# A change to a kernel

A Trainium2 kernel in raw Bass. Each change is traced through the code before it is run; then its result is given, and at the end why.

## The inputs

From the reference program:

~~~python
D_MODEL = 1024
BATCH = 1
SEQ = 256
DEPTH = 2
HEAD_DIM = 64
ROPE_THETA = 10000.0
EPS = 1e-6
SWA_WIDTH = D_MODEL // 2
SWA_Q_HEADS = SWA_WIDTH // HEAD_DIM
SWA_KV_HEADS = SWA_Q_HEADS // 4
SWA_GROUP = SWA_Q_HEADS // SWA_KV_HEADS
WINDOW = 128
BLOCK = 128
DIFF_V_DIM = 2 * HEAD_DIM
DIFF_WIDTH = D_MODEL - SWA_WIDTH
DIFF_HEADS = DIFF_WIDTH // DIFF_V_DIM
MIX_WIDTH = SWA_WIDTH + DIFF_WIDTH
COL_QA = SWA_Q_HEADS * HEAD_DIM
COL_KA = SWA_KV_HEADS * HEAD_DIM
COL_VA = SWA_KV_HEADS * HEAD_DIM
COL_QD = DIFF_HEADS * 2 * HEAD_DIM
COL_KD = DIFF_HEADS * 2 * HEAD_DIM
COL_VD = DIFF_HEADS * DIFF_V_DIM
IN_COLS = COL_QA + COL_KA + COL_VA + COL_QD + COL_KD + COL_VD
SPLITS = [COL_QA, COL_QA + COL_KA, COL_QA + COL_KA + COL_VA,
          COL_QA + COL_KA + COL_VA + COL_QD,
          COL_QA + COL_KA + COL_VA + COL_QD + COL_KD]
D_FF = 3584
N_EXPERTS = 8
TOP_K = 2
MOE_ROWS = 256
N_DENSE = (DEPTH + 1) // 2
N_MOE = DEPTH // 2
N_MOD = 6
def setup_inputs(seed: int = 0) -> dict:
    key = jax.random.key(seed)
    ks = jax.random.split(key, 24)
    f32 = jnp.float32
    nrm = lambda k, shape, s: jax.random.normal(k, shape, f32) * s
    D, F, E = D_MODEL, D_FF, N_EXPERTS
    return {
        "x": nrm(ks[0], (BATCH, SEQ, D), 1.0),
        "c": nrm(ks[1], (BATCH, D), 1.0),
        "positions": jnp.broadcast_to(jnp.arange(SEQ, dtype=jnp.int32)[None, :], (BATCH, SEQ)),
        "ada_w": nrm(ks[2], (DEPTH, D, N_MOD * D), D ** -0.5),
        "ada_b": nrm(ks[3], (DEPTH, N_MOD * D), 0.02),
        "norm_mix_g": 1.0 + nrm(ks[4], (DEPTH, D), 0.02),
        "norm_ffn_g": 1.0 + nrm(ks[5], (DEPTH, D), 0.02),
        "w_in": nrm(ks[6], (DEPTH, D, IN_COLS), D ** -0.5),
        "w_out": nrm(ks[7], (DEPTH, MIX_WIDTH, D), MIX_WIDTH ** -0.5),
        "sink": nrm(ks[8], (DEPTH, SWA_Q_HEADS), 0.5),
        "lam_q1": nrm(ks[9], (DEPTH, HEAD_DIM), 0.1),
        "lam_k1": nrm(ks[10], (DEPTH, HEAD_DIM), 0.1),
        "lam_q2": nrm(ks[11], (DEPTH, HEAD_DIM), 0.1),
        "lam_k2": nrm(ks[12], (DEPTH, HEAD_DIM), 0.1),
        "subln_g": 1.0 + nrm(ks[13], (DEPTH, DIFF_V_DIM), 0.02),
        "ffn_w_gate": nrm(ks[14], (N_DENSE, D, F), D ** -0.5),
        "ffn_w_up": nrm(ks[15], (N_DENSE, D, F), D ** -0.5),
        "ffn_w_down": nrm(ks[16], (N_DENSE, F, D), F ** -0.5),
        "router_w": nrm(ks[17], (N_MOE, D, E), D ** -0.5),
        "moe_w_gate": nrm(ks[18], (N_MOE, E, D, F), D ** -0.5),
        "moe_w_up": nrm(ks[19], (N_MOE, E, D, F), D ** -0.5),
        "moe_w_down": nrm(ks[20], (N_MOE, E, F, D), F ** -0.5),
        "final_g": 1.0 + nrm(ks[21], (D,), 0.02),
    }
def setup_inputs(seed=0):
    import zlib
    import numpy as np
    out = dict(_drawn_inputs(seed))
    spreads = {}
    factors = {'norm_mix_g': 2.72,
     'sink': 64.0,
     'lam_q1': 4.274,
     'lam_q2': 2.974,
     'subln_g': 3.343,
     'final_g': 7.581}
    for name, (base, spread) in spreads.items():
        noise = np.random.default_rng([zlib.crc32(name.encode()), seed]).standard_normal(out[name].shape)
        drawn = base * np.exp(spread * noise) if base else spread * noise
        out[name] = __import__('jax').numpy.asarray(drawn.astype(out[name].dtype))
    for name, factor in factors.items():
        out[name] = (out[name] * factor).astype(out[name].dtype)
    return out
~~~

## The kernel

This version passes the check below. Parts that the changes do not touch are left out, as marked.

~~~python
import math
from contextlib import ExitStack
import numpy as np
import concourse.bass as bass
from concourse import mybir
ALU = mybir.AluOpType
ACT = mybir.ActivationFunctionType
AX_X = mybir.AxisListType.X
F32 = mybir.dt.float32
F32R = mybir.dt.float32r
I32 = mybir.dt.int32
U32 = mybir.dt.uint32
P = 128
D = 1024
SEQ = 256
DEPTH = 2
NT = SEQ // P
KD = D // P
# ... lines 19 to 28 left out
HB = BLOCK // 2
# ... lines 30 to 39 left out
IN_CHUNKS = 5
OUT_CHUNKS = 2
# ... lines 42 to 50 stand in the diff
FF_BASE = [b + OUT_PARTS for b in OUT_BASE]
UNITS = 16
# ... lines 53 to 63 left out
def pair(i):
    return (i + 4) % 8
# ... lines 66 to 92 left out
def plan_ring():
    loads, holder, plan = [0] * RING, [None] * RING, {}
    def put(name, slot, holds):
        plan[name] = (slot, holder[slot], loads[slot] + 16)
        loads[slot] += 16
        holder[slot] = holds
    def mixer(layer, at):
        for c in range(IN_CHUNKS):
            put(("in", layer, c), (at + c) % RING, ("split", IN_BASE[layer] + 2 * c + 2))
        put(("out", layer, 0), (at + IN_CHUNKS) % RING, ("split", OUT_BASE[layer] + 2))
        for i, (of, n) in enumerate(ADA_LATER[layer]):
            put(("ada", of, n), (at + IN_CHUNKS + 1 + i) % RING, ("ada", ADA_CHUNKS * of + n + 1))
        put(("out", layer, 1), RING - 1, ("split", OUT_BASE[layer] + 4))
    for n in range(ADA_FIRST):
        put(("ada", 0, n), n % RING, ("ada", n + 1))
    mixer(0, ADA_FIRST)
    plan["dense"] = list(loads)
# ... lines 110 to 115 stand in the diff
def build(nc, x_in, c_in, positions, inv_freq, ada_w, ada_b, mix_g, ffn_g, w_in, w_out, sink,
          lam_q1, lam_k1, lam_q2, lam_k2, subln_g, w_gate, w_up, w_down,
          router_w, moe_gate, moe_up, moe_down, final_g, out):
    plan = plan_ring()
    with ExitStack() as ctx:
# ... lines 121 to 149 left out
        modrow = place("modrow", [P, 3, 512], F32, at)
# ... lines 151 to 162 left out
        PT = place("PT", [P, 2, 4, P], F32, at + 13312)
# ... lines 164 to 170 left out
        act_sb = place("act", [P, 2, HB], F32, at + 2048)
        aTh = place("actT_hi", [P, 2, 2, P], F32R, at + 4096)
        aTl = place("actT_lo", [P, 2, 2, P], F32R, at + 6144)
# ... lines 174 to 179 left out
        ident = place("ident", [P, P], F32)
        iota_row = place("iota_row", [P, P], F32)
        ones = place("ones", [P, P], F32)
        before = place("before", [P, P], F32)
# ... lines 184 to 186 left out
        c_rep = place("c_rep", [P, KD, 32], F32)
# ... lines 188 to 255 left out
        ps = ctx.enter_context(nc.psum_tensor("ps", [P, 8, 512], F32))
# ... lines 257 to 261 left out
        bias_loaded, table_ready = sem("bias_loaded"), sem("table_ready")
# ... lines 263 to 265 left out
        ada_used, mod_ready, cols_ps, cols_ready = sem("ada_used"), sem("mod_ready"), sem("cols_ps"), sem("cols_ready")
# ... lines 267 to 272 left out
        pt_ps, pt_done, o_ps, o_done = sem("pt_ps"), sem("pt_done"), sem("o_ps"), sem("o_done")
# ... lines 274 to 276 left out
        at_ps, at_hi, at_lo = sem("at_ps"), sem("at_hi"), sem("at_lo")
# ... lines 278 to 309 left out
        ] + [(lamv[:, i, :], lam.rearrange("l n -> (l n)").partition_broadcast(P))
             for i, lam in enumerate((lam_q1, lam_k1, lam_q2, lam_k2))]
# ... lines 312 to 322 left out
        moe_up_v = moe_up[0].rearrange("e (k p) n -> e p k n", p=P)
        moe_down_v = moe_down[0].rearrange("e (t j p) n -> e t p j n", p=P, j=4)
# ... lines 325 to 330 stand in the diff
        def straight_parts(kind, layer, c):
            base = IN_BASE[layer] + 2 * c + (IN_PARTS if kind == "out" else 0)
# ... lines 333 to 335 left out
            for h in range(2):
# ... lines 337 to 341 left out
                    freed = FF_BASE[0] + PARTS * (NB - 1) + 2 * i + h + 1
                else:
# ... lines 344 to 351 stand in the diff
                if holder is None:
                    return
                what, value = holder
                if what == "ada":
                    sp.wait_ge(ada_used, value)
                else:
                    sp.wait_ge(hi_done, value)
                    sp.wait_ge(lo_done, value)
            def load(name, dst, src):
                slot, holder, _ = plan[name]
                free(holder)
                sp.dma_start(dst, src).then_inc(w_loaded[slot], 16)
            def ada(chunks):
                for layer, n in chunks:
                    slot = plan[("ada", layer, n)][0]
                    load(("ada", layer, n), W[:, slot, :].rearrange("p (k n) -> p k n", k=2),
                         ada_v[layer, n // 4, n % 4])
            def columns_in(layer):
                for c in range(IN_CHUNKS):
                    n = 512 if c < IN_CHUNKS - 1 else 256
                    slot = plan[("in", layer, c)][0]
                    load(("in", layer, c), W[:, slot, 0:KD * n].rearrange("p (k n) -> p k n", k=KD),
                         in_v[layer, :, :, 512 * c:512 * c + n])
            def columns_out(layer, c):
                slot = plan[("out", layer, c)][0]
# ... lines 377 to 383 left out
            def dense():
                gate_v, up_v, down_v = dense_v
                with sp.Fori(0, NB) as j:
                    for c in range(2):
                        value = j * PARTS + (FF_BASE[0] - PARTS + 2 * c + 2)
                        sp.wait_ge(hi_done, value)
                        sp.wait_ge(lo_done, value)
                        dst = W[:, c, :].rearrange("p (k g n) -> p k g n", k=4, g=2)
                        for g, view in enumerate((gate_v, up_v)):
                            src = view[0, bass.ds(j, 1), :, 4 * c:4 * c + 4, :]
                            sp.dma_start(dst[:, :, g, :], src.rearrange("b p k n -> p (b k) n")).then_inc(
                                w_loaded[c], 16)
                    value = j * PARTS + FF_BASE[0]
                    sp.wait_ge(hi_done, value)
                    sp.wait_ge(lo_done, value)
# ... lines 399 to 401 left out
            def load_gate_up(e, n, p):
# ... lines 403 to 405 left out
                for g, view in enumerate((moe_gate_v, moe_up_v)):
                    src = view[bass.ds(e, 1), :, k:k + per, 1024 * n:1024 * n + WIDE[n]]
                    sp.dma_start(dst[:, :, g, :], src.rearrange("a p k n -> p (a k) n")).then_inc(
                        m_loaded[RAW_OF[p]], 16)
            def load_down(e, t, r):
                dst = raw[r][:].rearrange("p (j n) -> p j n", n=D)
                for h in range(2):
                    src = moe_down_v[bass.ds(e, 1), t, :, 2 * h:2 * h + 2, :]
                    sp.dma_start(dst[:, 2 * h:2 * h + 2, :], src.rearrange("a p j n -> p (a j) n")).then_inc(
                        m_loaded[r], 16)
            def store_y(s):
                sp.wait_ge(y_ready, s + 1)
                sp.dma_start(y_rows[bass.ds(s, 1)].rearrange("a p n -> p (a n)"), ysb[:]).then_inc(y_stored, 16)
            def first_free(r):
                if r < 2:
                    sp.wait_ge(ada_used, 2 * ADA_CHUNKS)
                elif r == 2:
                    sp.wait_ge(hi_done, OUT_BASE[1] + 4)
                    sp.wait_ge(lo_done, OUT_BASE[1] + 4)
                elif r == 4:
                    sp.wait_ge(parts_used, OUT_BASE[1] + 2)
                else:
                    sp.wait_ge(parts_used, IN_BASE[1] + IN_PARTS)
            def slot(s, e, before, first=False):
                def room(p):
# ... lines 431 to 433 left out
                    else:
                        sp.wait_ge(m_used, value)
                for n in range(NPH):
# ... lines 437 to 439 left out
                    if n == 1:
                        sp.wait_ge(rows_put, 16 * 2 * NT)
                        if not first:
                            sp.wait_ge(turned_ps, s)
                        sp.dma_start(xs_rows[:], x_rows[bass.ds(s + 1, 1)].rearrange("a p n -> p (a n)")).then_inc(
                            rows_in, 16)
                    for d, p in enumerate(DOWN_AT[n]):
# ... lines 447 to 455 left out
            def last_down(slots, e):
                sp.wait_ge(m_used, slots * CHUNKS + (16 - CHUNKS))
                load_down(e, 6, 0)
            for dst, src in row_loads:
# ... lines 460 to 467 stand in the diff
                slot(s + 1, s + 1, s)
            sp.wait_ge(table_ready, 1)
            with sp.Fori(0, MAX_OVER) as o:
                used = sp.value_load(table[0:1, 1, bass.ds(o, 1)], min_val=0, max_val=1)
                with sp.If(used > 0):
                    prior = sp.value_load(table[0:1, 0, bass.ds(o, 1)], min_val=0, max_val=N_EXP - 1)
                    e = sp.value_load(table[0:1, 0, bass.ds(o + 1, 1)], min_val=0, max_val=N_EXP - 1)
                    slot(o + N_EXP, e, prior)
            extra = sp.value_load(table[0:1, 1, MAX_OVER:MAX_OVER + 1], min_val=0, max_val=MAX_OVER)
            final = sp.value_load(table[0:1, 0, bass.ds(extra, 1)], min_val=0, max_val=N_EXP - 1)
            last_down(extra + N_EXP, final)
            for i, t in enumerate(tiles_of(2 * DEPTH)):
                sp.wait_ge(out_ready, i + 1)
                sp.dma_start(out[0, t * P:t * P + P, :], xn[:, t, :]).then_inc(out_written, 16)
            sp.wait_ge(out_written, 16 * NT)
        @block.gpsimd
        def _(pool):
            pool.memset(ident[:], 0.0).then_inc(setup_done, 1)
# ... lines 486 to 489 left out
            pool.affine_select(out=ident[:], in_=ident[:], compare_op=ALU.not_equal, fill=1.0, base=0,
# ... lines 491 to 504 left out
            def spread_gate(layer, which):
                r, done = 1 + which, (gate_mix, gate_ff)[which]
                pool.wait_ge(mod_ready, 3 * layer + r + 1)
                for h in range(2):
                    g = 2 * which + h
                    for j in range(4):
                        pool.dma_start(gate[32 * j:32 * j + 32, which, 512 * h:512 * h + 512],
                                       modrow[32 * g:32 * g + 32, r, :]).then_inc(done, 16)
# ... lines 513 to 538 left out
        def _(act):
            for t in range(NT):
                act.dma_start(x[:, t, :], x_in[0, t * P:t * P + P, :]).then_inc(x_loaded, 16)
            for dst, src in bias_loads(0, slice(0, 1)):
                act.dma_start(dst, src).then_inc(bias_loaded, 16)
# ... lines 544 to 547 left out
            def high(q, wslot, hslot, off, n, loaded, freed):
# ... lines 549 to 551 left out
                act.activation(halves(hslot)[0][:, off:off + n], W[:, wslot, off:off + n],
                               ACT.Copy).then_inc(hi_done, 1)
# ... lines 554 to 556 left out
            def square(n):
                done, first, step = ((x_loaded, 16 * NT, 0), (x_mixed, 3, 1), (x_ffn, 2, 2), (x_mixed, 7, 1),
                                     (moe_done, 1, 1))[n]
                for i, t in enumerate(tiles_of(n)):
# ... lines 561 to 563 left out
            def split_transposed(n):
                for kk in range(KD // 2):
                    act.wait_ge(tr_copied, 4 * n + kk + 1)
                    act.activation(hTh[:, 2 * kk:2 * kk + 2, :],
                                   tmp[:, kk % 2, :].rearrange("p (k n) -> p k n", k=2),
                                   ACT.Copy).then_inc(tr_hi, 1)
            def attention(layer):
                for m in range(0, QK_TILES // 2, 2):
                    act.wait_ge(qkT_ps, 7 * layer + m + 1)
                    act.activation(qkT[:, 2 * m:2 * m + 2, :], ps[:, 2, :].rearrange("p (m n) -> p m n", m=2),
                                   ACT.Copy).then_inc(qkT_even, 1)
                for i in range(UNITS + 2):
                    if i % 8 == 0 and i:
                        t = i // 8 - 1
                        act.wait_ge(o_done, UNITS * layer + 8 * t + 4)
                        for h in range(N_DIFF):
# ... lines 580 to 585 stand in the diff
                        if i >= 2:
                            act.wait_ge(pt_ps, u - 1)
                        for h in range(2):
                            src = scores[:, par, h, :] if m < 4 else ps[:, 4 + 2 * par + h, 0:SEQ]
                            e = act.activation(E[:, par, h, :], src, ACT.Exp, bias=negm[:, q, h:h + 1],
                                               scale=SCALE, accum_out=sums[:, q, h:h + 1])
# ... lines 592 to 605 stand in the diff
                     b * per + (loads[i // 2] + per), b * PARTS + (base + i - 5))
            def dense():
                base, nu = FF_BASE[0], 4
                part = lambda b, i: high_part(base, plan["dense"], b, i)
                def silu(b, i):
                    if i < nu - 1:
                        act.wait_ge(gu_ps, b * (nu - 1) + (i + 1))
# ... lines 613 to 639 stand in the diff
                act.dma_start(x_rows.rearrange("s p n -> p s n"),
                              fing[:].unsqueeze(1).broadcast_to([P, N_SLOT + 1, D])).then_inc(rows_filled, 16)
# ... lines 642 to 646 left out
            def chunk_high(s, p):
# ... lines 648 to 653 left out
                act.activation(raw_hi[HIGH_OF[p]][:], raw[RAW_OF[p]][:], ACT.Copy).then_inc(m_hi, 1)
            def act_turned(f, wide):
                n = wide // P
                act.wait_ge(m_at_ps, f)
                act.activation(maTh[:, 0:n, :], ps[:, 6:8, :].rearrange("p b (j n) -> p (b j) n", n=P)[:, 0:n, :],
                               ACT.Copy).then_inc(m_at_hi, 1)
# ... lines 660 to 667 left out
            def first_input():
                for half in range(2):
# ... lines 670 to 680 left out
                    act.activation(hTh[:, ks, 0:P], xsT[:, ks, P:], ACT.Copy).then_inc(slot_hi if half else first_hi, 1)
            def input_high(n):
                act.wait_ge(xs_ready, n)
                act.activation(hTh[:, :, 0:P], xsT[:, :, P:], ACT.Copy).then_inc(slot_hi, 1)
            def slot(s, first=False):
# ... lines 686 to 720 left out
            def last_down(slots):
                act.wait_ge(m_loaded[0], slots * (32 * RAW_OF.count(0)) + 32)
                act.wait_ge(m_used, slots * CHUNKS + (18 - CHUNKS))
                act.activation(raw_hi[0][:], raw[0][:], ACT.Copy).then_inc(m_hi, 1)
                act_turned(slots * NPH, WIDE[3])
                act.wait_ge(turned_pick, 1)
                act.activation(pickT[:], ps[:, 2, 0:NT * P].rearrange("p (t n) -> p t n", t=NT),
                               ACT.Copy).then_inc(pick_copied, 1)
# ... lines 729 to 735 left out
            for layer in range(DEPTH):
# ... lines 737 to 740 left out
                for c in range(1, IN_CHUNKS):
                    straight("in", layer, c)
                    if not layer and c == 1:
                        for dst, src in bias_loads(0, slice(1, 3)):
                            act.dma_start(dst, src).then_inc(bias_loaded, 16)
# ... lines 746 to 748 left out
                if not layer:
                    act.wait_ge(cols_ps, 1)
                    act.wait_ge(bias_loaded, 128)
                    for dst, src in bias_loads(1, slice(0, 1)):
                        act.dma_start(dst, src).then_inc(bias_loaded, 16)
# ... lines 754 to 756 left out
                if not layer:
                    act.wait_ge(late_loaded, 32)
                    act.activation(rwh[:], rw[:], ACT.Copy).then_inc(rw_hi, 1)
# ... lines 760 to 762 left out
                    for dst, src in bias_loads(1, slice(1, 3)):
                        act.dma_start(dst, src).then_inc(bias_loaded, 16)
# ... lines 765 to 793 left out
        def _(dve):
# ... lines 795 to 806 left out
            def setup():
# ... lines 808 to 812 left out
                for which, quarter in ((0, 0.0), (1, 0.25)):
# ... lines 814 to 821 left out
                    then(dve.tensor_scalar(arg[:, which], src, quarter * 2 * math.pi, None, ALU.add))
# ... lines 823 to 827 left out
                for i in range(2):
                    then(dve.tensor_tensor(lamv[:, 2 * i, :], lamv[:, 2 * i, :], lamv[:, 2 * i + 1, :], ALU.mult))
                    last = dve.reduce_sum(lams[:, i, :], lamv[:, 2 * i, :].rearrange("p (l n) -> p l n", l=DEPTH), AX_X)
# ... lines 831 to 833 left out
                for layer in range(DEPTH):
                    start = 0.8 - 0.6 * math.exp(-0.3 * layer)
                    dve.tensor_scalar(neglam[:, layer:layer + 1], neglam[:, layer:layer + 1], -start, None, ALU.add)
# ... lines 837 to 840 left out
            def columns():
                dve.wait_ge(vec_ps, 1)
                then(dve.tensor_copy(vcols[:], ps[:, 3, 0:40]))
                dve.tensor_copy(c_rep[:], vcols[:, 0:KD].unsqueeze(2).broadcast_to([P, KD, 32])).then_inc(vec_cols, 1)
# ... lines 845 to 851 stand in the diff
                    i = dve.tensor_copy(modc[:, layer, 2 * r:2 * r + 2, :].rearrange("p a (b i) -> p (a b) i", i=4),
                                        ps[:, bank, :].rearrange("p (i g x) -> p g i x", g=4, x=32)[:, :, :, 0])
                then(i)
                for layer, (a, b) in NEW_KINDS[n]:
                    f = 0 if a == 0 else 1
                    g = KD * (1 + 2 * f + layer)
                    i = dve.scalar_tensor_tensor(out=A[:, layer, f, :], in0=modc[:, layer, 3 * f + 1, :], scalar=1.0,
                                                 in1=vcols[:, g:g + KD], op0=ALU.add, op1=ALU.mult)
                i.then_inc(cols_ready, 1)
                dve.wait_ge(cols_ready, n + 1)
            def normalise(n):
                for i, t in enumerate(tiles_of(n)):
                    dve.wait_ge(sq_done, NT * n + i + 1)
                    dve.tensor_scalar(ms[:, t:t + 1], ssq[:, t:t + 1], 1.0 / D, EPS, ALU.mult,
                                      ALU.add).then_inc(ms_done, 1)
                for i, t in enumerate(tiles_of(n)):
# ... lines 868 to 896 left out
            def rope(layer, c, t):
# ... lines 898 to 901 left out
                bank = ps[:, (2 * c + t) % 2, :]
# ... lines 903 to 929 left out
            def maxima(layer, i):
                u, par, q, m, t = UNITS * layer + i, i % 2, i % 4, pair(i), i // 8
                dve.wait_ge(s_ps, u + 1)
                raw = ps[:, 4 + 2 * par:6 + 2 * par, 0:SEQ]
                if m < 4:
# ... lines 935 to 940 left out
                    dve.tensor_tensor(sinkm[:, q, :], sinks[:, h:h + 2], negm[:, q, :],
                                      ALU.add).then_inc(max_done, 1)
# ... lines 943 to 945 left out
            def probabilities(layer, i):
                u, par, q, m = UNITS * layer + i, i % 2, i % 4, pair(i)
# ... lines 948 to 953 left out
                else:
# ... lines 955 to 958 left out
                    dve.scalar_tensor_tensor(out=E[:, par, 0, :], in0=E[:, par, 1, :], scalar=nl[:, q:q + 1],
                                             in1=E[:, par, 0, :], op0=ALU.mult, op1=ALU.add).then_inc(probs_done, 1)
            def head_out(layer, i):
                u, par, q, m, t = UNITS * layer + i, i % 2, i % 4, pair(i), i // 8
                dve.wait_ge(o_ps, u + 1)
# ... lines 964 to 971 left out
            def attention(layer):
# ... lines 973 to 976 left out
                for i in range(UNITS + 3):
                    if i < UNITS:
                        maxima(layer, i)
                    if 1 <= i <= UNITS:
# ... lines 981 to 983 left out
                    if i % 8 == 1 and i > 1:
# ... lines 985 to 987 left out
                        dve.tensor_scalar(ms_d[:, four], ssq_d[:, four], 1.0 / P, EPS, ALU.mult,
                                          ALU.add).then_inc(dms_done, 1)
# ... lines 990 to 996 left out
                                                     in1=subgs[:, layer, :], op0=ALU.mult,
                                                     op1=ALU.mult).then_inc(mix_done, 1)
# ... lines 999 to 1006 stand in the diff
                    low_part(FF_BASE[0], 0, 1)
                for c in range(OUT_CHUNKS):
                    for t in range(NT):
# ... lines 1010 to 1015 left out
                        dve.tensor_tensor(x[:, t, cols], x[:, t, cols], tmp[:, t, :], ALU.add).then_inc(x_mixed, 1)
# ... lines 1017 to 1024 left out
            def dense():
                base, nu = FF_BASE[0], 4
                part = lambda b, i: low_part(base, b, i)
                def gated(b, i):
# ... lines 1029 to 1053 stand in the diff
                one(0, False)
                with dve.Fori(0, NB - 2) as j:
# ... lines 1056 to 1071 left out
            def slot(s, first=False):
# ... lines 1073 to 1129 left out
            def dense_out():
                dve.wait_ge(gate_ff, 8 * 16)
                for t in range(NT):
# ... lines 1133 to 1136 left out
                    for h in range(2):
                        cols = slice(512 * h, 512 * h + 512)
                        then(dve.tensor_tensor(tmp[:, h, :], ps[:, 2 * t + h, :], gate[:, 1, cols], ALU.mult))
                        dve.tensor_tensor(x[:, t, cols], x[:, t, cols], tmp[:, h, :], ALU.add).then_inc(x_ffn, 1)
            def route():
# ... lines 1142 to 1158 left out
                dve.tensor_tensor(chosen[:], oh[:, :, 0, :], oh[:, :, 1, :], ALU.add).then_inc(chosen_ready, 1)
# ... lines 1160 to 1202 left out
            def split_weights():
# ... lines 1204 to 1218 left out
                dve.tensor_tensor(pickw[:], pickw[:], pickT[:], ALU.add).then_inc(pick_last, 1)
# ... lines 1220 to 1235 left out
            for layer in range(DEPTH):
                first = [part[:-1] for part in straight_parts("in", layer, 0)]
                if not layer:
# ... lines 1239 to 1246 stand in the diff
                straight("in", layer, 1)
                for c in range(IN_CHUNKS):
# ... lines 1249 to 1251 left out
                        straight("in", layer, c + 2)
                    elif c + 2 == IN_CHUNKS:
# ... lines 1254 to 1260 stand in the diff
                dve.wait_ge(x_mixed, 4 * layer + 4)
                normalise(2 * layer + 1)
# ... lines 1263 to 1270 left out
            dve.wait_ge(gate_ff, 8 * 16 * DEPTH)
# ... lines 1272 to 1276 left out
            slot(0, True)
            with dve.Fori(0, N_EXP - 1) as s:
                slot(s + 1)
            dve.wait_ge(table_ready, 1)
            with dve.Fori(0, MAX_OVER) as o:
                used = dve.value_load(table[0:1, 1, bass.ds(o, 1)], min_val=0, max_val=1)
                with dve.If(used > 0):
                    slot(o + N_EXP)
            extra = dve.value_load(table[0:1, 1, MAX_OVER:MAX_OVER + 1], min_val=0, max_val=MAX_OVER)
            last_down(extra + N_EXP)
            last_slot()
            dve.wait_ge(late_loaded, 32)
# ... lines 1289 to 1295 stand in the diff
                if q == 0 and layer + r:
                    pe.wait_ge(mod_ready, 3 * layer + r)
# ... lines 1298 to 1309 stand in the diff
                mm.then_inc(cols_ps, 1)
            def transpose_all(n):
                for kk in range(KD // 2):
                    if kk >= 2:
                        pe.wait_ge(tr_copied, 4 * n + kk - 1)
                    for h in range(2):
                        for t in range(NT):
                            at = (2 * kk + h) * P
                            mm = pe.transpose(ps[:, 2 + kk % 2, h * SEQ + t * P:h * SEQ + t * P + P],
                                              xn[:, t, at:at + P], ident[:])
# ... lines 1320 to 1327 left out
            def project(kind, layer, c, split=None):
# ... lines 1329 to 1331 left out
                for t in range(NT):
                    if kind == "in":
# ... lines 1334 to 1336 left out
                        bank = i % 2
                    else:
                        bank = 4 + 2 * c + t
# ... lines 1340 to 1351 left out
            def attention(layer):
                pe.wait_ge(rope_done, 2 * IN_CHUNKS * (layer + 1))
                for m in range(QK_TILES // 2):
# ... lines 1355 to 1357 left out
                    for h in range(2):
                        for t in range(NT):
                            mm = pe.transpose(ps[:, 2 + m % 2, h * SEQ + t * P:h * SEQ + t * P + P],
                                              qk[:, t, (2 * m + h) * P:(2 * m + h) * P + P], ident[:])
# ... lines 1362 to 1364 left out
                for i in range(UNITS + 3):
                    if i < UNITS:
                        u, par, m, t = UNITS * layer + i, i % 2, pair(i), i // 8
                        if i >= 2:
                            pe.wait_ge(exp_done, u - 1)
                        for h in range(2):
# ... lines 1371 to 1373 left out
                                q_tile, k_tile = 2 + m, 6 + m
                            rows = slice(HEAD * h, HEAD * h + HEAD)
# ... lines 1376 to 1384 stand in the diff
                        if i >= 3:
                            pe.wait_ge(pt_done, u)
                        for n in range(4 if m < 4 else 2):
# ... lines 1388 to 1393 stand in the diff
                        if i >= 5:
                            pe.wait_ge(o_done, u - 1)
                        for h in range(2 if m < 4 else 1):
                            width = HEAD if m < 4 else P
                            col = (m // 2) * HEAD if m < 4 else P + (m - 4) * P
                            for kt in range(NT):
                                mm = pe.matmul(ps[:, par, h * width:h * width + width], PT[:, par, 2 * h + kt, :],
                                               v[:, kt, col:col + width], start=(kt == 0), stop=(kt == NT - 1))
                        mm.then_inc(o_ps, 1)
            def gate_up(i, ks, b, is_first):
# ... lines 1404 to 1406 left out
                for k in ks:
# ... lines 1408 to 1413 left out
                               k == 0, k == KD - 1)
                    if i == 3 and k % 2 == 1:
# ... lines 1416 to 1425 stand in the diff
                if 0 in ns:
                    pe.wait_ge(at_hi, b * 4 + (i + 1))
                    pe.wait_ge(at_lo, b * 4 + (i + 1))
                    if i % 2 == 0:
                        wait_part(b * PARTS + (FF_BASE[0] + 4 + half))
                for n in ns:
                    k = 2 * half + n
                    for h in range(2):
                        cols = slice(512 * h, 512 * h + 512)
                        mm = three(ps[:, 2 * t + h, :], aTh[:, i % 2, n, :], aTl[:, i % 2, n, :],
# ... lines 1436 to 1438 left out
                elif is_last and i == 2:
                    mm.then_inc(tile_ps, 1)
            def dense():
                def one(b, is_first, is_last):
# ... lines 1443 to 1460 stand in the diff
                    if k % 2 == 0:
                        pe.wait_ge(tr_lo, 4 * 5 + k // 2 + 1)
                    for i, (w, a) in enumerate(((rwh, hTh), (rwl, hTh), (rwh, hTl), (rwl, hTl))):
# ... lines 1464 to 1467 left out
                for t in range(NT):
                    mm = pe.transpose(ps[:, 6, t * N_EXP:t * N_EXP + N_EXP], lgT[:, t * P:t * P + P],
                                      ident[0:N_EXP, 0:N_EXP])
# ... lines 1471 to 1515 left out
            def slot(s, first=False):
# ... lines 1517 to 1543 left out
            def last_down(slots):
# ... lines 1545 to 1553 left out
                for i in range(4):
                    t, h = tiles_of(2 * DEPTH)[i // 2], i % 2
# ... lines 1556 to 1559 left out
            pe.transpose(ps[:, 3, 0:40], vecrows[:], ident[0:40, 0:40]).then_inc(vec_ps, 1)
            pe.wait_ge(vec_cols, 1)
            for layer in range(DEPTH):
                if not layer:
                    for n in range(ADA_FIRST):
                        ada_chunk(0, n)
                    mod_columns(0)
                    pe.wait_ge(cols_ready, 1)
                pe.wait_ge(xn_done, 4 * layer + 2)
                transpose_all(3 * layer)
                for c in range(IN_CHUNKS):
                    project("in", layer, c, 3 * layer)
# ... lines 1572 to 1583 stand in the diff
                if not layer:
                    dense()
# ... lines 1586 to 1588 left out
            slot(0, True)
            with pe.Fori(0, N_EXP - 1) as s:
                slot(s + 1)
            pe.wait_ge(table_ready, 1)
            with pe.Fori(0, MAX_OVER) as o:
                used = pe.value_load(table[0:1, 1, bass.ds(o, 1)], min_val=0, max_val=1)
                with pe.If(used > 0):
                    slot(o + N_EXP)
# ... lines 1597 to 1616 left out
~~~

## The check

Each version is built for the chip and then run in the instruction-level simulator with its race detector on. The run must end, and the outputs must be finite and agree with the reference within bounds. A version can fail by a data race, a semaphore race, a deadlock, NaN or inf, wrong values, a read of memory that it has not written, or a refusal by the build. The simulator fills memory that was never written with NaN and refuses most reads of bytes that still belong to an earlier tile.

## Change 1, to the kernel above

~~~diff
--- before.py
+++ after.py
@@ -42,9 +42,10 @@
 ADA_CHUNKS = 12
 RING = 3
 ADA_FIRST = 4
-ADA_LATER = [[(0, n) for n in range(ADA_FIRST, ADA_CHUNKS)] + [(1, n) for n in range(ADA_FIRST)],
-             [(1, n) for n in range(ADA_FIRST, ADA_CHUNKS)]]
-ADA_STEP = [0, 0, 1] + [2 * (i - 2) for i in range(3, ADA_CHUNKS)]
+ADA_LATER = [[(layer, n) for n in range(ADA_FIRST, ADA_CHUNKS)] for layer in range(DEPTH)]
+ADA_STEP = [0, 0, 1, 2, 4, 6, 8, 10]
+ADA_DENSE = [(1, n) for n in range(ADA_FIRST)]
+ADA_DENSE_SLOT = [0, 1, 2, 1]
 IN_PARTS, OUT_PARTS = 2 * IN_CHUNKS, 2 * OUT_CHUNKS
 IN_BASE = [0, IN_PARTS + OUT_PARTS + NB * PARTS]
 OUT_BASE = [b + IN_PARTS for b in IN_BASE]
@@ -110,6 +111,8 @@
     for c, dmas in enumerate((2, 2, 1)):
         loads[c] += 16 * dmas * NB
         holder[c] = ("split", FF_BASE[0] + PARTS * (NB - 1) + 2 * c + 2)
+    for (of, n), slot in zip(ADA_DENSE, ADA_DENSE_SLOT):
+        put(("ada", of, n), slot, ("ada", ADA_CHUNKS * of + n + 1))
     mixer(1, 0)
     plan["experts"] = list(loads)
     return plan
@@ -325,6 +328,8 @@
         def gu_view(t, n):
             return t[:].rearrange("p (k g n) -> p k g n", g=2, n=WIDE[n])
         hg_ff = [t[:].rearrange("p c (k g n) -> p c k g n", k=4, g=2) for t in (Hg, Lg)]
+        def turn_bank(i, one_bank):
+            return ps[:, 6, (i % 2) * 2 * P:(i % 2) * 2 * P + 2 * P] if one_bank else ps[:, 6 + i % 2, 0:2 * P]
         hd_ff = [t[:].rearrange("p (k n) -> p k n", n=D) for t in (Hd, Ld)]
         def halves(hslot):
             return (Hg[:, hslot, :], Lg[:, hslot, :]) if hslot < 2 else (Hd[:], Ld[:])
@@ -344,8 +349,8 @@
                     freed = 0
                 yield base + h, plan[(kind, layer, c)][0], hslot, h * n, n, freed
         block = ctx.enter_context(nc.Block())
-        COLUMN_ROUNDS = [((0, 0, 0),), ((0, 1, 0), (0, 2, 1), (1, 0, 6)), ((1, 1, 0), (1, 2, 1))]
-        NEW_KINDS = [[(0, (0, 2))], [(0, (2, 6)), (1, (0, 2))], [(1, (2, 6))]]
+        COLUMN_ROUNDS = [((0, 0, 0),), ((0, 1, 0), (0, 2, 1)), ((1, 0, 7),), ((1, 1, 0), (1, 2, 1))]
+        NEW_KINDS = [[(0, (0, 2))], [(0, (2, 6))], [(1, (0, 2))], [(1, (2, 6))]]
         @block.sync
         def _(sp):
             def free(holder):
@@ -460,8 +465,9 @@
                 sp.dma_start(dst, src).then_inc(rows_loaded, 16)
             ada([(0, n) for n in range(ADA_FIRST)])
             mixer(0)
-            sp.wait_ge(ada_used, ADA_CHUNKS + ADA_FIRST)
+            sp.wait_ge(ada_used, ADA_CHUNKS)
             dense()
+            ada(ADA_DENSE)
             mixer(1)
             slot(0, 0, None, True)
             with sp.Fori(0, N_EXP - 1) as s:
@@ -580,6 +586,14 @@
                             at = WIN_WIDTH + h * P
                             act.activation(qk[:, t, h * P:h * P + P], xn[:, t, at:at + P], ACT.Square,
                                            accum_out=ssq_d[:, N_DIFF * t + h:N_DIFF * t + h + 1]).then_inc(dsq_done, 1)
+                    if i >= 2:
+                        u, par, m = UNITS * layer + i - 2, i % 2, pair(i - 2)
+                        n = 4 if m < 4 else 2
+                        act.wait_ge(pt_ps, u + 1)
+                        if i >= 4:
+                            act.wait_ge(o_ps, u - 1)
+                        act.activation(PT[:, par, 0:n, :], ps[:, 3, 0:n * P].rearrange("p (k n) -> p k n", k=n),
+                                       ACT.Copy).then_inc(pt_done, 1)
                     if i < UNITS:
                         u, par, q, m = UNITS * layer + i, i % 2, i % 4, pair(i)
                         act.wait_ge(max_done, u + 1)
@@ -592,14 +606,6 @@
                         if m < 4:
                             e = act.activation(sinke[:, q, :], sinkm[:, q, :], ACT.Exp)
                         e.then_inc(exp_done, 1)
-                    if i >= 2:
-                        u, par, m = UNITS * layer + i - 2, i % 2, pair(i - 2)
-                        n = 4 if m < 4 else 2
-                        act.wait_ge(pt_ps, u + 1)
-                        if i >= 4:
-                            act.wait_ge(o_ps, u - 1)
-                        act.activation(PT[:, par, 0:n, :], ps[:, 3, 0:n * P].rearrange("p (k n) -> p k n", k=n),
-                                       ACT.Copy).then_inc(pt_done, 1)
             def high_part(base, loads, b, i):
                 per = 32 if i < 4 else 16
                 high(None, i // 2, i // 2, (i % 2) * PART, PART,
@@ -613,27 +619,26 @@
                     else:
                         act.wait_ge(parts_used, b * PARTS + (base + 4))
                     act.activation(sg[:, i % 2, :], ps[:, 4 + i % 2, 0:HB], ACT.Silu).then_inc(silu_done, 1)
-                def turned(b, i):
+                def turned(b, i, one_bank):
                     act.wait_ge(at_ps, b * nu + (i + 1))
-                    act.activation(aTh[:, i % 2, :, :],
-                                   ps[:, 6 + i % 2, 0:2 * P].rearrange("p (k n) -> p k n", k=2),
+                    act.activation(aTh[:, i % 2, :, :], turn_bank(i, one_bank).rearrange("p (k n) -> p k n", k=2),
                                    ACT.Copy).then_inc(at_hi, 1)
                 def one(b, is_last):
                     part(b, 4)
                     part(b, 5)
                     silu(b, 0)
                     for i in range(1, nu - 1):
-                        turned(b, i - 1)
+                        turned(b, i - 1, is_last)
                         silu(b, i)
                     if not is_last:
                         part(b + 1, 0)
-                    turned(b, nu - 2)
+                    turned(b, nu - 2, is_last)
                     if not is_last:
                         part(b + 1, 1)
                     silu(b, nu - 1)
                     if not is_last:
                         part(b + 1, 2)
-                    turned(b, nu - 1)
+                    turned(b, nu - 1, is_last)
                     if not is_last:
                         part(b + 1, 3)
                 one(0, False)
@@ -845,7 +850,8 @@
             def mod_round(layer, r):
                 dve.wait_ge(ada_used, ADA_CHUNKS * layer + 4 * r + 4)
                 dve.wait_ge(bias_loaded, 64 * (1 + 2 * layer + (1 if r else 0)))
-                dve.tensor_tensor(modrow[:, r, :], ps[:, 2, :], modrow[:, r, :], ALU.add).then_inc(mod_ready, 1)
+                bank = 7 if (layer, r) == (1, 0) else 2
+                dve.tensor_tensor(modrow[:, r, :], ps[:, bank, :], modrow[:, r, :], ALU.add).then_inc(mod_ready, 1)
             def mod_columns(n):
                 dve.wait_ge(cols_ps, n + 1)
                 for layer, r, bank in COLUMN_ROUNDS[n]:
@@ -999,8 +1005,6 @@
                     for k, (of, n) in enumerate(ADA_LATER[layer]):
                         if n % 4 == 3 and ADA_STEP[k] + 1 == i:
                             mod_round(of, n // 4)
-                if ADA_STEP[len(ADA_LATER[layer]) - 1] == UNITS + 2:
-                    mod_round(ADA_LATER[layer][-1][0], ADA_LATER[layer][-1][1] // 4)
             def mixed(layer):
                 if not layer:
                     low_part(FF_BASE[0], 0, 0)
@@ -1029,25 +1033,24 @@
                     dve.wait_ge(silu_done, b * nu + (i + 1))
                     dve.tensor_tensor(act_sb[:, i % 2, :], sg[:, i % 2, :], ps[:, 4 + i % 2, HB:2 * HB],
                                       ALU.mult).then_inc(act_done, 1)
-                def turned(b, i):
+                def turned(b, i, one_bank):
                     dve.wait_ge(at_hi, b * nu + (i + 1))
-                    dve.tensor_tensor(aTl[:, i % 2, :, :],
-                                      ps[:, 6 + i % 2, 0:2 * P].rearrange("p (k n) -> p k n", k=2),
+                    dve.tensor_tensor(aTl[:, i % 2, :, :], turn_bank(i, one_bank).rearrange("p (k n) -> p k n", k=2),
                                       aTh[:, i % 2, :, :].bitcast(F32), ALU.subtract).then_inc(at_lo, 1)
                 def one(b, is_last):
                     part(b, 4)
                     part(b, 5)
                     gated(b, 0)
                     for i in range(1, nu - 1):
-                        turned(b, i - 1)
+                        turned(b, i - 1, is_last)
                         gated(b, i)
-                    turned(b, nu - 2)
+                    turned(b, nu - 2, is_last)
                     if not is_last:
                         part(b + 1, 0)
                     gated(b, nu - 1)
                     if not is_last:
                         part(b + 1, 1)
-                    turned(b, nu - 1)
+                    turned(b, nu - 1, is_last)
                     if not is_last:
                         part(b + 1, 2)
                         part(b + 1, 3)
@@ -1239,8 +1242,10 @@
                     mod_round(0, 0)
                     mod_columns(0)
                 else:
+                    mod_round(1, 0)
                     dense_out()
                     normalise(2 * layer)
+                    mod_columns(2)
                 low(*first[0])
                 split_transposed(3 * layer, 0)
                 low(*first[1])
@@ -1254,7 +1259,7 @@
                         straight("out", layer, 0)
                 attention(layer)
                 split_transposed(3 * layer + 1, None)
-                mod_columns(layer + 1)
+                mod_columns(2 * layer + 1)
                 straight("out", layer, 1)
                 dve.wait_ge(gate_mix, 8 * 16 * (layer + 1))
                 mixed(layer)
@@ -1289,7 +1294,7 @@
             normalise(4)
         @block.tensor
         def _(pe):
-            def ada_chunk(layer, n):
+            def ada_chunk(layer, n, bank=2):
                 slot, _, loaded = plan[("ada", layer, n)]
                 r, q = n // 4, n % 4
                 pe.wait_ge(w_loaded[slot], loaded)
@@ -1298,12 +1303,12 @@
                 for kk in range(2):
                     k = 2 * q + kk
                     for g in range(4):
-                        mm = pe.matmul(ps[32 * g:32 * g + 32, 2, :], c_rep[:, k, :],
+                        mm = pe.matmul(ps[32 * g:32 * g + 32, bank, :], c_rep[:, k, :],
                                        W[:, slot, kk * 2048 + g * 512:kk * 2048 + g * 512 + 512],
                                        start=(k == 0), stop=(k == KD - 1))
                 mm.then_inc(ada_used, 1)
             def mod_columns(n):
-                pe.wait_ge(mod_ready, (1, 4, 6)[n])
+                pe.wait_ge(mod_ready, (1, 3, 4, 6)[n])
                 for _, r, bank in COLUMN_ROUNDS[n]:
                     for i in range(4):
                         mm = pe.transpose(ps[:, bank, i * P:i * P + P], modrow[:, r, i * P:i * P + P], ident[:])
@@ -1376,9 +1381,6 @@
                             mm = pe.matmul(ps[:, 4 + 2 * par + h, 0:SEQ], qkT[rows, q_tile, t * P:t * P + P],
                                            qkT[rows, k_tile, :], start=True, stop=True)
                         mm.then_inc(s_ps, 1)
-                    for k, (of, n) in enumerate(ADA_LATER[layer]):
-                        if ADA_STEP[k] == i:
-                            ada_chunk(of, n)
                     if 2 <= i <= UNITS + 1:
                         u, par, m = UNITS * layer + i - 2, i % 2, pair(i - 2)
                         pe.wait_ge(probs_done, u + 1)
@@ -1388,6 +1390,9 @@
                             mm = pe.transpose(ps[:, 3, n * P:n * P + P],
                                               E[:, par, n // 2, (n % 2) * P:(n % 2) * P + P], ident[:])
                         mm.then_inc(pt_ps, 1)
+                    for k, (of, n) in enumerate(ADA_LATER[layer]):
+                        if ADA_STEP[k] == i:
+                            ada_chunk(of, n)
                     if i >= 3:
                         u, par, m = UNITS * layer + i - 3, (i - 3) % 2, pair(i - 3)
                         pe.wait_ge(pt_done, u + 1)
@@ -1416,10 +1421,13 @@
                         mm.then_inc(parts_used, 1)
                     elif i < 3 and k == KD - 1:
                         mm.then_inc(gu_ps, 1)
-            def turn(i, b):
+            def turn(i, b, one_bank):
                 pe.wait_ge(act_done, b * 4 + (i + 1))
+                if one_bank:
+                    pe.wait_ge(at_lo, b * 4 + i)
                 for n in range(2):
-                    mm = pe.transpose(ps[:, 6 + i % 2, n * P:n * P + P], act_sb[:, i % 2, n * P:n * P + P], ident[:])
+                    mm = pe.transpose(turn_bank(i, one_bank)[:, n * P:n * P + P], act_sb[:, i % 2, n * P:n * P + P],
+                                      ident[:])
                 mm.then_inc(at_ps, 1)
             def down(i, ns, b, is_first, is_last=False):
                 half, t = i // 2, i % 2
@@ -1443,18 +1451,23 @@
                     gate_up(0, range(KD), b, is_first)
                     for i in range(1, 4):
                         gate_up(i, range(0, KD // 2), b, is_first)
-                        turn(i - 1, b)
+                        turn(i - 1, b, is_last)
                         gate_up(i, range(KD // 2, KD), b, is_first)
+                        if is_last:
+                            ada_chunk(*ADA_DENSE[i - 1], 7)
                         if i < 3:
                             down(i - 1, (0, 1), b, is_first)
                     down(2, (0,), b, is_first)
-                    turn(3, b)
+                    turn(3, b, is_last)
                     down(2, (1,), b, is_first, is_last)
+                    if is_last:
+                        ada_chunk(*ADA_DENSE[3], 7)
                     down(3, (0, 1), b, is_first)
                 one(0, True, False)
                 with pe.Fori(0, NB - 2) as j:
                     one(j + 1, False, False)
                 one(NB - 1, False, True)
+                mod_columns(2)
             def route():
                 pe.wait_ge(rw_lo, 1)
                 for k in range(KD):
@@ -1572,12 +1585,10 @@
                 attention(layer)
                 pe.wait_ge(mix_done, NT * N_DIFF * (layer + 1))
                 pe.wait_ge(o_done, UNITS * (layer + 1))
-                pe.wait_ge(mod_ready, (4, 6)[layer])
+                pe.wait_ge(mod_ready, (3, 6)[layer])
                 transpose_all(3 * layer + 1)
-                mod_columns(layer + 1)
+                mod_columns(2 * layer + 1)
                 for c in range(OUT_CHUNKS):
-                    if c:
-                        pe.wait_ge(cols_ready, layer + 2)
                     project("out", layer, c, 3 * layer + 1)
                 pe.wait_ge(xn_done, 4 * layer + 4)
                 transpose_all(3 * layer + 2)
~~~

### Trace

1. Hunks in order.
   - Constants: `ADA_LATER` becomes eight chunks per layer. `ADA_STEP` has eight entries. Chunks (1,0..3) become `ADA_DENSE`, in slots 0,1,2,1.
   - `plan_ring`: four `put` calls after the dense accounting.
   - `turn_bank`: bank 6 halves or banks 6/7.
   - `COLUMN_ROUNDS`/`NEW_KINDS`: four rounds, with (1,0) in bank 7.
   - SP: waits `ada_used` 12 (was 16), then `ada(ADA_DENSE)` after `dense()`.
   - ACT attention: the PT copy moves before the exp.
   - ACT/DVE dense: `turned` takes `one_bank`.
   - DVE: `mod_round` picks bank 7 for (1,0) and the tail round is removed. `mod_round(1,0)` and `mod_columns(2)` come at layer 1's start.
   - PE: `ada_chunk` takes a bank; `mod_columns` waits become 1,3,4,6; ada moves after the PT transposes; `turn` gains an `at_lo` wait; the last block runs the chunks; the `cols_ready` wait before output chunk 1 goes.

2. Ring, layer 0. `mixer(0, 4)` puts ada i at slot (10+i)%3: 1,2,0,1,2,0,1,2. Output chunk 1 goes to slot 2 with holder `("ada", 12)`. Are dense's first loads safe? Slots 0 and 1 last hold ada chunks, covered by `ada_used` 12 = 4+8. Slot 2 holds output 1, covered by `hi_done`/`lo_done >= FF_BASE[0]`. The lowered constant equals the new chunk count.

3. Ring, dense chunks. (1,0) in slot 0 waits for splits to FF_BASE+PARTS*(NB-1)+2, (1,1) in slot 1 to +4, (1,2) in slot 2 to +6. (1,3) in slot 1 waits `ada_used` 14, the count after (1,1). Parts 0–3 of the last block are split during block NB-2. Parts 4 and 5 are split at the head of `one(NB-1)`, before PE's third chunk is needed. Layer 1's inputs inherit holders 13, 16 and 15. SP issues `ada(ADA_DENSE)` between `dense()` and `mixer(1)`, the order of the puts. No cycle follows: ACT and DVE reach those splits without these chunks.

4. Bank 7 in the last block. Block NB-2 used it for turns 1 and 3. Can chunk (1,0) write while DVE still reads? PE first runs `turn(0, b, True)`, which waits `at_lo >= b*4`, so every lo read of earlier turns has completed. DVE's lo waits `at_hi`, so the ACT reads are done too. No later turn in this block names bank 7; `down` writes banks 0–3 and gate/up banks 4–5. The Trainium skill's PSUM page makes two engines in one bank and quadrant a collision even at disjoint columns; the `at_lo` wait excludes it here.

5. Bank 6 halves. Turn 1 writes columns 256–511 after `at_lo >= b*4+1`; turn 2 writes 0–255 after `b*4+2`; turn 3 after `b*4+3`. DVE runs gated(0), turned(0), gated(1), turned(1), gated(2), turned(2), gated(3), so `act_done` for turn i already follows turned(i-1). Neither collision nor deadlock. All three engines pass `is_last` as `one_bank`.

6. Accumulation. Chunk (1,0) starts at k=0 on each of four 32-partition quadrants, and k runs to 7 at chunk (1,3). No other start reaches bank 7 meanwhile. For q=0 PE waits `mod_ready` 3, satisfied in layer 0. `c_rep` is still read by layer 1's later chunks.

7. After dense. DVE's `mod_round(1,0)` waits `ada_used` 12+0+4 = 16, met by the chunk issued after `down(2)`; `down(3)` then writes banks 2–3, not 7. It raises `mod_ready` to 4, PE's `mod_columns(2)` transposes into bank 7, and `cols_ps` becomes 3. DVE waits 3, copies kinds 0–1 and forms `A[:,1,0]` before its own `split_transposed(3, 0)`. Layer 1 scores touch bank 7 only after `rope_done`, later in DVE order.

8. Removed `cols_ready` wait. It kept output chunk 1 (banks 6, 7) off old column bank 6. Layer 0 columns now use banks 0 and 1, and output projection uses 4–7. Dense writes banks 0 and 1 after `xn_done` 4; DVE's normalise, on which that depends, follows its `mod_columns(1)`. Covered.

9. Attention reorder. At i the PT copy waits `pt_ps >= 16L+i-1`; the exp waited `pt_ps, u - 1`, the same number, so no new `pt_ps` dependency precedes the exp. The copy's `o_ps` wait for i≥4 names unit i-4, which PE issues at its step i-1 from an ACT copy of step i-2. PE's transposes need `pt_done` of unit i-3. No cycle.

10. Rounds in attention. Chunk n=7 is at step 2, its round at DVE i=3; chunk 8 at step 4 waits `mod_ready` 2. Chunk 11 is at step 10, its round at i=11, within 19 trips. The removed tail round served the old step 18. `mod_ready` counts 1,2,3 | 4 | 5,6 match PE's waits and `spread_gate`'s 2,3,5,6.

11. `modrow[:,0,:]` holds layer 1's bias through dense. Does a dense buffer overlap it? `modrow` stands at `at` (6144 bytes) and `act` at `at + 2048`, but seven lines before `act` and twelve after `modrow` are left out, so whether `at` is the same is undecided. `at + 13312` for PT equals 5120+4096+4096, sizes that would fit v, E and scores, which suggests `at` moved; this is an inference.

12. `bias_loaded` 192. The third bias load follows a wait of 128. The fourth load's preceding lines are left out; formerly `cols_ps` 2 implied the third had landed, and now it does not. If nothing else waits 192 there, DVE's wait could be met by mixed increments. The printed lines do not decide it.

13. Weighing. Ring, bank, column and count changes all close. The riskiest new access is PE's write to bank 7 in the last block, closed by `pe.wait_ge(at_lo, b * 4 + i)`. Residual doubt lies in `modrow`'s address and the fourth bias load, neither shown at fault. The forecast is a pass.

Verdict before the run: it passes the check (chance of passing: 66 in 100).

### Result

The version failed with a semaphore race.

~~~text
SemaphoreRace: DVE (I-2825) waits for semaphore $107 bias_loaded >= 192, which can be met by Activation (I-1121) (incremented it to 144), Activation (I-1122) (incremented it to 160), Activation (I-1123) (incremented it to 176), Activation (I-1124) (incremented it to 192) and also by Activation (I-1276) (incremented it to 208), Activation (I-1277) (incremented it to 224), Activation (I-1278) (incremented it to 240), Activation (I-1279) (incremented it to 256): on hardware the wait may pass after either.
~~~

## Trying a fix

Step 12 found this fault: DVE's `mod_round(1, 0)` wait for 192 can be met by the fourth bias load (I-1276 to I-1279, up to 256) instead of the third (I-1121 to I-1124). The fourth load must follow all 192 counted increments, so Activation waits for them before issuing it.

~~~diff
--- before.py
+++ after.py
@@ -766,4 +766,5 @@
                     act.wait_ge(gate_mix, 8 * 16)
                     act.wait_ge(gate_ff, 8 * 16)
+                    act.wait_ge(bias_loaded, 192)
                     for dst, src in bias_loads(1, slice(1, 3)):
                         act.dma_start(dst, src).then_inc(bias_loaded, 16)
~~~

Three loads of four DMAs give 192, so the new wait counts every increment issued so far, and the fourth load is ordered after them. It cannot block, because Activation issued those DMAs earlier and none needs later work. The waits for 64, 128 and 256 keep their counts. What remains is a second fault hidden behind the first, chiefly an overlap of `modrow` row 0 with a dense buffer; attention's own use of `modrow` makes that unlikely. Chance of passing: 85 in 100.

The patched version passed the check.

The run confirms that Activation's wait for 192 closes the race, and the patched version was not run on a chip. The patch cures the fault and gives up only the overlap of issuing the fourth load while the third is in flight. "The fourth load must follow all 192 counted increments" is too strong: following DVE's wait would also do. A semaphore of its own for the fourth load is another remedy. The forecast's view of `modrow` rests on left-out offsets.

## Why change 1 failed

An increment that a wait does not count is safe when it is ordered after the wait, or after the increments that the wait counted. Here it was ordered after neither; the rule is the one that the race detector applies.

Before the change, `mod_round(1, 0)` ran in layer 0's attention, and PE's `mod_columns(1)` waited for `mod_ready` 4, so the second `cols_ps` increment followed DVE's wait. Likely Activation's fourth group was held behind that increment or behind other DVE work after that wait; most of the lines that would show it are left out. The patch prints the two waits just before the group, on `gate_mix` and `gate_ff`. They need `mod_ready` 2 and 3, which DVE raises before its wait for 192, and the message shows that they do not order the group after that wait.

The Trainium skill's DMA page says that DMAs in flight sharing a semaphore can fill each other's count.

The trace in hindsight. Step 12 reached the right semaphore and left it: "If nothing else waits 192 there, DVE's wait could be met by mixed increments. The printed lines do not decide it." Its first sentence names the fault that the run reported. The message shows that nothing in the left-out lines gave the order, and the patched version passes with only that wait added.

The printed code leaned the same way. The fourth group stands under Activation's `if not layer`, `mod_round(1, 0)` now stands in DVE's `else` branch after dense, and `(1, 4, 6)[n]` became `(1, 3, 4, 6)[n]`. Step 12 itself noted the lost `cols_ps` link, yet step 13 filed it as residual doubt "neither shown at fault". The false step is step 13's "Ring, bank, column and count changes all close": the wait for 192 did not close.

Step 11's doubt over `modrow` was not reported for the failing version, and the patched version passes with the same placement.

To carry over. When a wait on a shared, growing count moves later, find the next increments beyond its value and the line that holds them until after the wait, or until after the increments that it counts. If there is neither, a wait for an intermediate count of DMA completions is suspect.
